# A change to a kernel

A Trainium2 kernel in Tile. Each change is traced through the code before it is run; then its result is given, and at the end why.

## The inputs

From the reference program:

~~~python
D_MODEL = 1024
BATCH = 1
SEQ = 256
DEPTH = 2
PL_DIM = 256
EPS = 1e-6
A_WIDTH = 512
A_GROUPS = 8
CONV_W = 3
SB_HEADS = 8
SB_HEAD_DIM = 64
SB_WIDTH = SB_HEADS * SB_HEAD_DIM
Q_BLOCK = 128
IN_EVEN = 3 * A_WIDTH + 3 * SB_WIDTH
MIX_EVEN = A_WIDTH + SB_WIDTH
C_WIDTH = 2048
C_GROUPS = 8
C_GROUP_DIM = C_WIDTH // C_GROUPS
CHUNK = 128
N_GROUPS = 4
EXP_PER_GROUP = 8
N_EXPERTS = N_GROUPS * EXP_PER_GROUP
TOP_K = 2
D_EXPERT = 256
N_EVEN = (DEPTH + 1) // 2
N_ODD = DEPTH // 2
kernel_name = "hybrid_conv_stickbreak_gmlp_hmoe"
_drawn_inputs = setup_inputs
def setup_inputs(seed: int = 0) -> dict:
    key = jax.random.key(seed)
    ks = jax.random.split(key, 24)
    D = D_MODEL
    return {
        "x": _nrm(ks[0], (BATCH, SEQ, D), 1.0),
        "p": _nrm(ks[1], (DEPTH, BATCH, SEQ, PL_DIM), 1.0),
        "norm_mix": _gain(ks[2], (DEPTH, D)),
        "norm_ffn": _gain(ks[3], (DEPTH, D)),
        "norm_pl": _gain(ks[4], (DEPTH, D)),
        "final_norm": _gain(ks[5], (D,)),
        "w_in_even": _nrm(ks[6], (N_EVEN, D, IN_EVEN), D ** -0.5),
        "conv_w_even": _nrm(ks[7], (N_EVEN, CONV_W, A_WIDTH), CONV_W ** -0.5),
        "w_out_even": _nrm(ks[8], (N_EVEN, MIX_EVEN, D), MIX_EVEN ** -0.5),
        "w_in_odd": _nrm(ks[9], (N_ODD, D, 2 * C_WIDTH), D ** -0.5),
        "g_v_odd": _gain(ks[10], (N_ODD, C_WIDTH)),
        "w_s_odd": _nrm(ks[11], (N_ODD, C_GROUPS, CHUNK, CHUNK), CHUNK ** -0.5),
        "b_s_odd": 1.0 + _nrm(ks[12], (N_ODD, C_GROUPS, CHUNK), 0.02),
        "w_out_odd": _nrm(ks[13], (N_ODD, C_WIDTH, D), C_WIDTH ** -0.5),
        "router_c": _nrm(ks[14], (DEPTH, D, N_GROUPS), D ** -0.5),
        "router_c_b": _nrm(ks[15], (DEPTH, N_GROUPS), 0.01),
        "router_f": _nrm(ks[16], (DEPTH, D, N_EXPERTS), D ** -0.5),
        "router_f_b": _nrm(ks[17], (DEPTH, N_EXPERTS), 0.01),
        "moe_w1": _nrm(ks[18], (DEPTH, N_EXPERTS, D, D_EXPERT), D ** -0.5),
        "moe_w3": _nrm(ks[19], (DEPTH, N_EXPERTS, D, D_EXPERT), D ** -0.5),
        "moe_w2": _nrm(ks[20], (DEPTH, N_EXPERTS, D_EXPERT, D), D_EXPERT ** -0.5),
        "w_pe": _nrm(ks[21], (DEPTH, PL_DIM, D), PL_DIM ** -0.5),
        "w_pg": _nrm(ks[22], (DEPTH, D, D), D ** -0.5),
    }
def setup_inputs(seed=0):
    import zlib
    import numpy as np
    out = dict(_drawn_inputs(seed))
    spreads = {}
    factors = {'norm_pl': 34.405,
     'final_norm': 7.271,
     'g_v_odd': 25.588,
     'b_s_odd': 17.959,
     'router_c_b': 24.66,
     'router_f_b': 3.669}
    for name, (base, spread) in spreads.items():
        noise = np.random.default_rng([zlib.crc32(name.encode()), seed]).standard_normal(out[name].shape)
        drawn = base * np.exp(spread * noise) if base else spread * noise
        out[name] = __import__('jax').numpy.asarray(drawn.astype(out[name].dtype))
    for name, factor in factors.items():
        out[name] = (out[name] * factor).astype(out[name].dtype)
    return out
~~~

## The kernel

This version passes the check below. Parts that the changes do not touch are left out, as marked.

~~~python
from contextlib import ExitStack
import concourse.bass as bass
import concourse.tile as tile
from concourse import mybir
from concourse.bass import ds
F32 = mybir.dt.float32
F32R = mybir.dt.float32r
BF16 = mybir.dt.bfloat16
I32 = mybir.dt.int32
AF = mybir.ActivationFunctionType
ALU = mybir.AluOpType
AX = mybir.AxisListType
P = 128
T = 256
D = 1024
KD = 8
EPS = 1e-6
NG = 4
EPG = 8
NE = 32
DE = 256
HEADS = 8
NEG = -1.0e30
BUFS = 14
SPARE = 4
UP_PIECES = 2
DOWN_PIECES = 2
MIX_PIECES = 1
AHEAD = 2
BIG_BUFS = 6
GROW_BUFS = 1
OVER_AT = 20
WARM = 26
EVEN_ENG = "aadada"
def body(tc, x, p, norm_mix, norm_ffn, norm_pl, final_norm,
         w_in_even, conv_w_even, w_out_even,
         w_in_odd, g_v_odd, w_s_odd, b_s_odd, w_out_odd,
         router_c, router_c_b, router_f, router_f_b,
         moe_w1, moe_w3, moe_w2, w_pe, w_pg, out, stop=None):
    nc = tc.nc
    ctx = ExitStack()
    ctx.enter_context(tc.manual_schedule())
    cp = ctx.enter_context(tc.tile_pool(name="cp", bufs=1))
    rawp = ctx.enter_context(tc.tile_pool(name="rawp", bufs=BUFS))
    bigp = ctx.enter_context(tc.tile_pool(name="bigp", bufs=BIG_BUFS))
    ap_ = ctx.enter_context(tc.tile_pool(name="actp", bufs=2))
    sp_ = ctx.enter_context(tc.tile_pool(name="smallp", bufs=2))
    pp = ctx.enter_context(tc.tile_pool(name="pp", bufs=2, space=bass.MemoryType.PSUM))
    def f(a):
        return a.bitcast(F32)
    def psum(name, tag="mm", dt=F32):
        n = 1024 if tag == "y" else 512
        return pp.tile([P, n], dt, name=name, tag=tag)
    def big(name, shape, dt=F32):
        return bigp.tile(shape, dt, name=name, tag="big")
    act_tag = {"att": "wa", "u": "wa", "sl": "wa", "ptok": "wa",
               "gt": "wb", "he": "wb",
               "hs": "wc", "yH": "wc", "gHL": "wc", "gTo": "wc",
               "rbc": "S", "rows": "ST", "grows": "ST", "jp": "S",
               "zc": "wd", "yL": "wd", "vsq": "wd", "Sov": "wd"}
    def act(name, shape, dt=F32):
        return ap_.tile(shape, dt, name=name, tag=act_tag.get(name, name),
                        bufs=1 if name == "junk" else 2)
    pairs = ("gts", "ss", "rstd", "msq")
    def small(name, shape, dt=F32):
        return sp_.tile(shape, dt, name=name, tag=name, bufs=2 if name in pairs else 1)
    loads, units = [], []
    pos = {"load": 0, "split": 0, "take": 0, "hold": 0}
    raws = {}
    done = {}
    def add_unit(srcs, eng="a", pieces=None):
        loads.append(srcs)
        width = sum(src.shape[1] * src.shape[2] for src, _ in srcs)
        units.append((width, eng, pieces or max(MIX_PIECES, len(srcs))))
    def emit_loads():
        while (pos["load"] < len(loads)
               and len(raws) + 2 * len(done) + 1 + SPARE + pos["hold"] <= BUFS):
            i = pos["load"]
            raw = rawp.tile([P, 2048], F32, name="raw", tag="raw")
            for src, o in loads[i]:
                a, b = src.shape[1], src.shape[2]
                nc.sync.dma_start(raw[:, o:o + a * b].rearrange("p (a b) -> p a b", b=b), src)
            raws[i] = raw
            pos["load"] += 1
    def split_pieces(i, apart=False):
        width, eng, pieces = units[i]
        wh = rawp.tile([P, 2048], F32R, name="wh", tag="raw")
        wl = rawp.tile([P, 2048], F32R, name="wl", tag="raw")
        raw = raws.pop(i)
        done[i] = (wh, wl)
        def hi(j):
            c = slice(j * width // pieces, (j + 1) * width // pieces)
            if eng == "a":
                nc.scalar.copy(wh[:, c], raw[:, c])
            else:
                nc.vector.tensor_copy(wh[:, c], raw[:, c])
        def lo(j):
            c = slice(j * width // pieces, (j + 1) * width // pieces)
            nc.vector.tensor_tensor(wl[:, c], raw[:, c], f(wh[:, c]), op=ALU.subtract)
        def piece(j):
            hi(j)
            lo(j)
        if apart:
            return [(lambda j=j: hi(j), lambda j=j: lo(j)) for j in range(pieces)]
        return [lambda j=j: piece(j) for j in range(pieces)]
    def ahead(n=None, between=None):
        while pos["split"] < min(pos["take"] + (AHEAD if n is None else n), len(units)):
            for i, pc in enumerate(split_pieces(pos["split"])):
                pc()
                if i == 0 and between is not None:
                    between()
                    between = None
            pos["split"] += 1
            emit_loads()
        if between is not None:
            between()
    def take(b, defer=False, keep=False):
        i = pos["take"]
        ahead(1 if defer else AHEAD + 1)
        pos["take"] += 1
        if not keep:
            for j in [j for j in done if j < i]:
                done.pop(j)
            emit_loads()
        return [w[:, 0:units[i][0]].rearrange("p (a b) -> p a b", b=b) for w in done[i]]
    def col_chunk(w, c0, parts=1, **kw):
        v = w[:, c0:c0 + 256].rearrange("(k p) n -> p k n", p=P)
        n = KD // parts
        add_unit([(v[:, i * n:(i + 1) * n, :], i * n * 256) for i in range(parts)],
                 **kw)
    def row_chunks(w, c0, eng="aa"):
        v = w[:, c0:c0 + 512].rearrange("(k p) n -> p k n", p=P)
        for k0 in (0, 4):
            add_unit([(v[:, k0:k0 + 4, :], 0)], eng[k0 // 4])
    def out_chunk(w, kt, **kw):
        add_unit([(w.rearrange("(k p) n -> p k n", p=P)[:, kt:kt + 2, :], 0)], **kw)
    def pe_chunk(li, n):
        add_unit([(w_pe[li].rearrange("(p j) n -> p j n", j=2)[:, :, n * 512:(n + 1) * 512], 0)])
    def moe_units(li):
        for e in range(NE + 1):
            if e < NE:
                for k0 in (0, 4):
                    add_unit([(w[li, e].rearrange("(p k) n -> p k n", k=KD)[:, k0:k0 + 4, :], o)
                              for w, o in ((moe_w1, 0), (moe_w3, 1024))], pieces=UP_PIECES)
            if e == NE:
                pe_chunk(li, 1)
            if e > 0:
                add_unit([(moe_w2[li, e - 1].rearrange("(p j) n -> p j n", j=2), 0)],
                         pieces=DOWN_PIECES)
# ... lines 150 to 157 left out
    EVEN_ORDER = [4, 0, 6, 2]
# ... lines 159 to 161 left out
    def layer_units(li):
        moe_units(li)
        for c0 in (0, 512):
            row_chunks(w_pg[li], c0, "da" if c0 == 0 else "aa")
    layer_units(0)
    for b in range(4):
# ... lines 168 to 170 left out
    for i in range(8):
        out_chunk(w_out_odd[0], 2 * i)
        if i < 6:
            col_chunk(w_in_odd[0], 256 * (i + 2))
    pe_chunk(1, 0)
    layer_units(1)
    def mm3(ps, xs, ws, start, stop):
        n = len(xs)
        seq = ([(x[0], w[0]) for x, w in zip(xs, ws)] + [(x[1], w[0]) for x, w in zip(xs, ws)]
               + [(x[0], w[1]) for x, w in zip(xs, ws)])
        for i, (x, w) in enumerate(seq):
            nc.tensor.matmul(ps, x, w, start=start and i == 0, stop=stop and i == 3 * n - 1)
    h = cp.tile([P, 2, D], F32, name="h")
    def gain(row):
        g = cp.tile([P, D], F32, name="grow", tag="grow", bufs=GROW_BUFS)
        nc.gpsimd.dma_start(g, row.to_broadcast([P, D]))
        return g
    grows = act("grows", [8, P])
    rows = act("rows", [28, P])
    nc.sync.dma_start(h[:, 0], x[0, 0:P, :])
    nc.scalar.dma_start(grows, norm_mix[0].rearrange("(j c) -> j c", c=P))
    nc.sync.dma_start(h[:, 1], x[0, P:T, :])
    emit_loads()
    nc.scalar.dma_start(rows[0:12, :], conv_w_even[0].rearrange("i (j c) -> (i j) c", c=P))
    nc.scalar.dma_start(rows[12:28, :], g_v_odd[0].rearrange("(j c) -> j c", c=P))
    jp = act("jp", [P, P])
    nc.gpsimd.iota(jp, pattern=[[1, P]], base=0, channel_multiplier=-1,
                   allow_small_or_imprecise_dtypes=True)
    ident = cp.tile([P, P], F32, name="ident")
    nc.vector.tensor_scalar(ident, jp, 0.0, None, op0=ALU.is_equal)
    mhalf = cp.tile([P, 2], F32, name="mhalf")
    nc.vector.memset(mhalf, -0.5)
    ident_b = cp.tile([P, P], BF16, name="ident_b")
    nc.vector.tensor_copy(ident_b, ident)
    negmask = cp.tile([P, P], BF16, name="negmask")
    nc.vector.tensor_scalar(negmask, jp, 0.0, NEG, op0=ALU.is_le, op1=ALU.mult)
    negtri = cp.tile([P, P], F32, name="negtri")
    nc.vector.tensor_scalar(negtri, jp, 0.0, -1.0, op0=ALU.is_le, op1=ALU.mult)
    negones = cp.tile([P, P], F32, name="negones")
    nc.vector.memset(negones, -1.0)
    upper_b = cp.tile([P, P], BF16, name="upper_b")
    nc.vector.tensor_scalar(upper_b, jp, 0.0, None, op0=ALU.is_gt)
    ones_b = cp.tile([P, P], BF16, name="ones_b")
    nc.vector.memset(ones_b, 1.0)
    causal = cp.tile([P, P], F32, name="causal")
    nc.vector.tensor_scalar(causal, jp, 0.0, None, op0=ALU.is_ge)
    slots = cp.tile([P, P], F32, name="slots")
    nc.gpsimd.iota(slots, pattern=[[1, P]], base=0, channel_multiplier=0,
                   allow_small_or_imprecise_dtypes=True)
    desc = cp.tile([P, 2, 8], F32, name="desc")
    nc.gpsimd.iota(desc, pattern=[[0, 2], [-1, 8]], base=8, channel_multiplier=0,
                   allow_small_or_imprecise_dtypes=True)
    gbase = cp.tile([P, 2, NG], F32, name="gbase")
    nc.gpsimd.iota(gbase, pattern=[[0, 2], [256, NG]], base=0, channel_multiplier=0,
                   allow_small_or_imprecise_dtypes=True)
    gbase_b = cp.tile([P, 2, NG], BF16, name="gbase_b")
    nc.vector.tensor_copy(gbase_b, gbase)
    gcols = cp.tile([P, 8], F32, name="gcols")
    cols = cp.tile([P, 28], F32, name="cols")
    conv_c, gv_c = 0, 12
    def make_cols(dst, src, n, warm=0):
        tpc = psum("tpc", "tp")
        for _ in range(warm):
            nc.tensor.matmul(tpc[:, 128:256], ident_b, ident_b, start=True, stop=True)
        nc.tensor.transpose(tpc[:, 0:n], src, ident[0:n, 0:n])
        nc.vector.tensor_copy(dst, tpc[:, 0:n])
    def router_operands(li):
        wr = cp.tile([P, KD, 36], F32, name=f"wr{li}", tag="wr")
        nc.gpsimd.dma_start(wr[:, :, 0:NG], router_c[li].rearrange("(k p) n -> p k n", p=P))
        nc.gpsimd.dma_start(wr[:, :, NG:36], router_f[li].rearrange("(k p) n -> p k n", p=P))
        br = cp.tile([P, 36], F32, name=f"br{li}", tag="br", bufs=2)
        nc.gpsimd.dma_start(br[:, 0:NG], router_c_b[li:li + 1, :].to_broadcast([P, NG]))
        nc.gpsimd.dma_start(br[:, NG:36], router_f_b[li:li + 1, :].to_broadcast([P, NE]))
        return wr, br
    class Norm:
        def __init__(self, g, gained=True):
            self.ss = small("ss", [P, 2, 2])
            self.g = g
            self.hg = big("hg", [P, 2, D]) if gained else None
            self.r = None
        def gained(self, tt, n):
            c = slice(n * 512, (n + 1) * 512)
            nc.vector.tensor_tensor(self.hg[:, tt, c], h[:, tt, c], self.g[:, c], op=ALU.mult)
        def square(self, tt, n):
            c = slice(n * 512, (n + 1) * 512)
            junk = act("junk", [P, 512], BF16)
            nc.scalar.activation(junk, h[:, tt, c], AF.Square, scale=1.0 / 32.0,
                                 accum_out=self.ss[:, tt, n:n + 1])
        def quarter(self, tt, n):
            self.gained(tt, n)
            self.square(tt, n)
        def rstd(self, tts=(0, 1)):
            if self.r is None:
                self.r = small("rstd", [P, 2])
            s = slice(tts[0], tts[-1] + 1)
            rstd_of(self.r[:, s], self.ss[:, s, 0], self.ss[:, s, 1])
            return self.r
        def rows(self):
            ps = psum("rb", "tp")
            for tt in range(2):
                nc.tensor.transpose(ps[:, tt * P:(tt + 1) * P],
                                    self.r[:, tt:tt + 1].to_broadcast([P, P]), ident)
            rb = act("rbc", [P, T])
            nc.vector.tensor_copy(rb, ps[:, 0:T])
            return rb
    def rstd_of(r, a, b):
        e = small("msq", [P, 2])[:, 0:a.shape[1]]
        nc.vector.scalar_tensor_tensor(e, a, EPS, b, op0=ALU.add, op1=ALU.add)
        nc.gpsimd.tensor_tensor(r, e, mhalf[:, 0:a.shape[1]], op=ALU.pow)
    def turn(norm, tt, n, hi, lo):
        tp = psum("tp", "tp")
        for j in range(4):
            k = 4 * n + j
            nc.tensor.transpose(tp[:, j * P:(j + 1) * P], norm.hg[:, tt, k * P:(k + 1) * P], ident)
        tv = tp.rearrange("p (k t) -> p k t", t=P)
        dh = hi[:, 4 * n:4 * n + 4, tt * P:(tt + 1) * P]
        nc.scalar.copy(dh, tv)
        nc.vector.tensor_tensor(lo[:, 4 * n:4 * n + 4, tt * P:(tt + 1) * P], tv, f(dh),
                                op=ALU.subtract)
    def proj_cols(xH, xL, first=False):
        wh, wl = take(256)
        ps = psum("pc")
        seqs = []
# ... lines 294 to 298 left out
        if first:
            seq = [m for i in range(3) for k in range(KD) for m in (seqs[0][i][k], seqs[1][i][k])]
        else:
            seq = [m for c in range(2) for i in range(3) for m in seqs[c][i]]
        for i, (o, w, xx) in enumerate(seq):
            st = i == 0 or (not first and i == 3 * KD)
            nc.tensor.matmul(o, w, xx, start=st, stop=True if first else i % (3 * KD) == 3 * KD - 1,
                             skip_group_check=first)
        return ps.rearrange("p (c t) -> p c t", t=T)
    def proj_rows(xH, xL, tag="mm", hook=None):
        pss = [psum("pr", tag)[:, 0:512] for _ in range(2)]
        for i in range(2):
            if i == 1 and hook is not None:
                hook()
            ahead()
            wh, wl = take(512, True)
            for tt in range(2):
                rows_part(pss[tt], xH, xL, wh, wl, i, tt, slice(0, 512))
        return pss
    def rows_part(ps, xH, xL, wh, wl, i, tt, c):
        s = slice(tt * P, (tt + 1) * P)
        mm3(ps, [(xH[:, 4 * i + k, s], xL[:, 4 * i + k, s]) for k in range(4)],
            [(wh[:, k, c], wl[:, k, c]) for k in range(4)], i == 0, i == 1)
    def out_acc(ps, ys, first, last, after=None, more=0):
        ahead(1 if last else AHEAD + 1 + more)
        wh, wl = take(D, True)
        for n in range(2):
            c = slice(n * 512, (n + 1) * 512)
            for tt in range(2):
                s = slice(tt * P, (tt + 1) * P)
                mm3(ps[tt][:, c], [(yH[:, s], yL[:, s]) for yH, yL in ys],
                    [(wh[:, j, c], wl[:, j, c]) for j in range(2)], first, last)
                if after is not None:
                    after(tt, n)
    def add_h(ps, tt, n):
        c = slice(n * 512, (n + 1) * 512)
        nc.vector.tensor_tensor(h[:, tt, c], h[:, tt, c], ps, op=ALU.add)
    def turn_plain(norm, tt, n, hT):
        tp = psum("tp", "tp")
        for j in range(4):
            k = 4 * n + j
            nc.tensor.transpose(tp[:, j * P:(j + 1) * P], norm.hg[:, tt, k * P:(k + 1) * P], ident)
        nc.scalar.copy(hT[:, 4 * n:4 * n + 4, tt * P:(tt + 1) * P],
                       tp.rearrange("p (k t) -> p k t", t=P))
    def finish_mixer(ops, ys, nxt, wr):
        hT = big("hT", [P, KD, T])
        lps = psum("lps", "mm")
        def logits(tt, n):
            for k in range(4 * n, 4 * n + 4):
                nc.tensor.matmul(lps[:, tt * 64:tt * 64 + 36], hT[:, k, tt * P:(tt + 1) * P],
                                 wr[:, k, :], start=(tt == 0 and k == 0), stop=True,
                                 skip_group_check=True)
        def after(tt, n):
            add_h(ops[tt][:, n * 512:(n + 1) * 512], tt, n)
            nxt.gained(tt, n)
            if n == 0 or tt == 0:
                nxt.square(tt, n)
            if (tt, n) == (0, 1):
                turn_plain(nxt, 0, 0, hT)
                turn_plain(nxt, 1, 0, hT)
        out_acc(ops, ys, False, True, after)
        turn_plain(nxt, 0, 1, hT)
        nxt.square(1, 1)
        nxt.rstd()
        logits(0, 0)
        logits(1, 0)
        (hi, lo), piece1 = split_pieces(pos["split"], apart=True)
        pos["split"] += 1
        hi()
        turn_plain(nxt, 1, 1, hT)
# ... lines 369 to 372 left out
    def bt(a):
        return a.unsqueeze(1).to_broadcast([P, 2, T])
    def even_mixer(norm, late_loads):
# ... lines 376 to 385 left out
        first = split_pieces(0, apart=True)
        pos["split"] = 1
        def view(a):
            return a.rearrange("p (a t) -> p a t", t=P)
# ... lines 390 to 394 left out
        first[0][0]()
        for k in range(KD):
            if k == 3:
                first[1][0]()
            nc.vector.scalar_tensor_tensor(view(xL[:, k, :]), xps[k // 2][:, k % 2],
                                           gcols[:, k:k + 1], view(f(xH[:, k, :])),
                                           op0=ALU.mult, op1=ALU.subtract)
        first[0][1]()
        first[1][1]()
        emit_loads()
        for n in range(2):
            norm.square(1, n)
        r = norm.rstd()
        late_loads()
        qk = big("qk", [P, 2, 4, T])
        ps = proj_cols(xH, xL, first=True)
        make_cols(cols, rows, 28)
        rb = norm.rows()
        nc.vector.scalar_tensor_tensor(qk[:, 0, 0:2, :], ps, 0.125, bt(rb), op0=ALU.mult,
                                       op1=ALU.mult)
        ps = proj_cols(xH, xL)
        nc.vector.scalar_tensor_tensor(qk[:, 0, 2:4, :], ps, 0.125, bt(rb), op0=ALU.mult,
                                       op1=ALU.mult)
        rb2 = act("rbc", [P, T])
        nc.vector.tensor_tensor(rb2, rb, rb, op=ALU.mult)
        for i in range(2):
            ps = proj_cols(xH, xL)
            nc.vector.tensor_tensor(qk[:, 1, 2 * i:2 * i + 2, :], ps, bt(rb), op=ALU.mult)
        vps = proj_rows(xH, xL)
        ahead()
        pT = turn_p(late["p"])
        v = big("v", [P, 2, 512])
        for tt in range(2):
            nc.scalar.activation(v[:, tt], vps[tt], AF.Copy, scale=r[:, tt:tt + 1])
        yH = big("yH", [P, 8, T], F32R)
        yL = big("yL", [P, 8, T], F32R)
        zs, sps, aTs = {}, {}, {}
        def att_z(hp):
            z = pp.tile([P, 2, 512], F32, name="z", tag="y")
            for i in range(2):
                rr = slice(i * 64, (i + 1) * 64)
                kT = qk[rr, 1, hp, :]
                qT = qk[rr, 0, hp, :]
                nc.tensor.matmul(z[:, i, 0:256], kT[:, 0:P], qT, start=True, stop=True)
                nc.tensor.matmul(z[:, i, 256:384], kT[:, P:T], qT[:, P:T], start=False, stop=True,
                                 skip_group_check=True)
                nc.tensor.matmul(z[:, i, 0:128], ident_b, negmask, start=False, stop=True,
                                 skip_group_check=True)
                nc.tensor.matmul(z[:, i, 256:384], ident_b, negmask, start=False, stop=True,
                                 skip_group_check=True)
            zs[hp] = z
        def att_soft(hps):
            for i, hp in enumerate(hps):
                zv = zs[hp][:, :, 0:384]
                sps[hp] = act("att", [P, 2, 384])
                if i == 0:
                    nc.scalar.activation(sps[hp], zv, AF.Abs)
                else:
                    nc.vector.tensor_scalar(sps[hp], zv, -1.0, None, op0=ALU.mult)
                    nc.vector.tensor_tensor(sps[hp], zv, sps[hp], op=ALU.max)
            for hp in hps:
                nc.scalar.activation(sps[hp], sps[hp], AF.Exp, scale=-1.0)
            for hp in hps:
                nc.scalar.activation(sps[hp], sps[hp], AF.Ln, bias=1.0)
            for hp in hps:
                nc.vector.scalar_tensor_tensor(sps[hp], zs[hp][:, :, 0:384], 0.0, sps[hp],
                                               op0=ALU.max, op1=ALU.add)
        def att_sum(hp):
            z, sp = zs[hp], sps[hp]
            for i in range(2):
                nc.tensor.matmul(z[:, i, 0:256], negtri, sp[:, i, 0:256], start=False, stop=True,
                                 skip_group_check=True)
                nc.tensor.matmul(z[:, i, 128:256], negones, sp[:, i, 256:384], start=False,
                                 stop=True, skip_group_check=True)
                nc.tensor.matmul(z[:, i, 256:384], negtri, sp[:, i, 256:384], start=False,
                                 stop=True, skip_group_check=True)
            nc.scalar.activation(sp, z[:, :, 0:384], AF.Exp)
            aTs[hp] = sp
        def att_av(hp):
            aT = aTs[hp]
            yb = psum("yb", "tp").rearrange("p (i t) -> p i t", t=T)
            for i in range(2):
                vs = slice(hp * P, (hp + 1) * P)
                nc.tensor.matmul(yb[:, i, :], v[:, 0, vs], aT[:, i, 0:256], start=True, stop=True)
                nc.tensor.matmul(yb[:, i, 128:256], v[:, 1, vs], aT[:, i, 256:384], start=False,
                                 stop=True, skip_group_check=True)
            for i in range(2):
                rr = slice(i * 64, (i + 1) * 64)
                nc.scalar.copy(yH[rr, 4 + hp, :], yb[rr, i, :])
                nc.vector.tensor_tensor(yL[rr, 4 + hp, :], yb[rr, i, :], f(yH[rr, 4 + hp, :]),
                                        op=ALU.subtract)
        def conv(gps, hs, i):
            zc = act("zc", [P, 2, T + 2])
            nc.vector.memset(zc[:, :, 0:2], 0.0)
            nc.vector.tensor_tensor(zc[:, :, 2:T + 2], gps, hs, op=ALU.mult)
            acc = act("hs", [P, 2, T])
            for c in range(2):
                j = 2 * i + c
                nc.vector.tensor_scalar(acc[:, c], zc[:, c, 0:T], cols[:, conv_c + j:conv_c + j + 1], None,
                                        op0=ALU.mult)
                for w in (1, 2):
                    nc.vector.scalar_tensor_tensor(acc[:, c], zc[:, c, w:T + w],
                                                   cols[:, conv_c + 4 * w + j:conv_c + 4 * w + j + 1],
                                                   acc[:, c],
                                                   op0=ALU.mult, op1=ALU.add)
            nc.vector.tensor_tensor(acc, acc, bt(rb), op=ALU.mult)
            return acc
        def conv_out(bps, acc, i):
            nc.vector.tensor_tensor(acc, bps, acc, op=ALU.mult)
            nc.scalar.copy(yH[:, 2 * i:2 * i + 2, :], acc)
            nc.vector.tensor_tensor(yL[:, 2 * i:2 * i + 2, :], acc, f(yH[:, 2 * i:2 * i + 2, :]),
                                    op=ALU.subtract)
        for i in range(2):
            pair = (2 * i, 2 * i + 1)
            for hp in pair:
                att_z(hp)
            att_soft(pair)
            hps = proj_cols(xH, xL)
            hs = act("hs", [P, 2, T])
            nc.vector.tensor_tensor(hs, hps, bt(rb2), op=ALU.mult)
            gps = proj_cols(xH, xL)
            for hp in pair:
                att_sum(hp)
            acc = conv(gps, hs, i)
            bps = proj_cols(xH, xL)
            for hp in pair:
                att_av(hp)
            conv_out(bps, acc, i)
        ops = [psum("ops", "y") for _ in range(2)]
        nxt = Norm(late["g"])
        for i, kt in enumerate(EVEN_ORDER):
            ys = [(yH[:, kt + j, :], yL[:, kt + j, :]) for j in range(2)]
            if i < 3:
                out_acc(ops, ys, i == 0, False, more=i == 2)
            if i == 3:
                lps, piece1 = finish_mixer(ops, ys, nxt, late["r"][0])
        return nxt, lps, piece1, pT
    def odd_mixer(norm, xH, xL, w_sT, b_bc, make_w_sT, g_next, ptok, wr, hook):
        rb = None
        v = [big("v0", [P, 4, 512]), big("v1", [P, 4, 512])]
        ssp = small("ssp", [P, 2, 4])
        for b in range(4):
            pss = proj_rows(xH, xL, ("mm", "y")[b % 2], hook=hook if b == 0 else None)
            if b == 0:
                r = norm.rstd()
            if b == 1:
                rb = norm.rows()
            if b == 2:
                make_w_sT()
                pT = turn_p(ptok)
            for tt in range(2):
                nc.scalar.activation(v[tt][:, b, :], pss[tt], AF.Gelu_apprx_tanh,
                                     scale=r[:, tt:tt + 1])
                sq = act("junk", [P, 512], BF16)
                nc.vector.scalar_tensor_tensor(sq, v[tt][:, b, :], 1.0 / 2048, v[tt][:, b, :],
                                               op0=ALU.mult, op1=ALU.mult,
                                               accum_out=ssp[:, tt, b:b + 1])
        def proj_u():
            ups = proj_cols(xH, xL)
            u = act("u", [P, 2, T])
            nc.vector.tensor_tensor(u, ups, bt(rb), op=ALU.mult)
            nc.scalar.activation(u, u, AF.Gelu_apprx_tanh)
            return u
        ss = small("ssv", [P, 2, 2])
        nc.vector.tensor_tensor(ss, ssp[:, :, 0:2], ssp[:, :, 2:4], op=ALU.add)
        rv = small("rv", [P, 2])
        rstd_of(rv, ss[:, :, 0], ss[:, :, 1])
# ... lines 562 to 564 left out
        def gate(i, u):
            gps = psum("gps", "tp").rearrange("p (j t) -> p j t", t=T)
            for j in range(2):
                dt = 2 * i + j
                for c in range(2):
                    vs = slice((dt % 4) * P, (dt % 4) * P + P)
                    nc.tensor.matmul(gps[:, j, c * P:(c + 1) * P], v[c][:, dt // 4, vs],
                                     wms[:, c, i, :], start=True, stop=True)
            gt = act("gt", [P, 2, T])
            for j in range(2):
                dt = 2 * i + j
                bb = b_bc[:, i, :].unsqueeze(1).to_broadcast([P, 2, P])
                nc.vector.scalar_tensor_tensor(
                    gt[:, j, :].rearrange("p (c t) -> p c t", t=P),
                    gps[:, j, :].rearrange("p (c t) -> p c t", t=P),
                    cols[:, gv_c + dt:gv_c + 1 + dt], bb, op0=ALU.mult, op1=ALU.add)
            nc.vector.tensor_tensor(gt, gt, u, op=ALU.mult)
            yH = act("yH", [P, 2, T], F32R)
            yL = act("yL", [P, 2, T], F32R)
            nc.scalar.copy(yH, gt)
            nc.vector.tensor_tensor(yL, gt, f(yH), op=ALU.subtract)
            return [(yH[:, j, :], yL[:, j, :]) for j in range(2)]
        u = proj_u()
# ... lines 588 to 591 left out
        for i in range(8):
            ys_next = gate(i + 1, u) if i < 7 else None
            if i < 7:
                out_acc(ops, ys, i == 0, False, more=i == 6)
            else:
                lps, piece1 = finish_mixer(ops, ys, nxt, wr)
            if i < 6:
# ... lines 599 to 601 left out
    def turn_p(ptok):
        pH = cp.tile([P, 2, T], F32R, name="pH", tag="pH")
        pL = cp.tile([P, 2, T], F32R, name="pL", tag="pL")
        for tt in range(2):
            tp = psum("tp", "tp")
            for k in range(2):
                nc.tensor.transpose(tp[:, k * P:(k + 1) * P], ptok[:, tt, k::2], ident)
            tv = tp[:, 0:256].rearrange("p (k t) -> p k t", t=P)
            dh = pH[:, :, tt * P:(tt + 1) * P]
            nc.scalar.copy(dh, tv)
            nc.vector.tensor_tensor(pL[:, :, tt * P:(tt + 1) * P], tv, f(dh), op=ALU.subtract)
        return pH, pL
    def embed(pT, wpe, pe, n, tt):
        pH, pL = pT
        wh, wl = wpe
        s = slice(tt * P, (tt + 1) * P)
        ps = psum("peps", "tp")
        mm3(ps, [(pH[:, j, s], pL[:, j, s]) for j in range(2)],
            [(wh[:, j, :], wl[:, j, :]) for j in range(2)], True, True)
        nc.scalar.copy(pe[:, tt, n * 512:(n + 1) * 512], ps)
    def moe(li, norm, lps, piece1, br, pT, g_next):
        hg = norm.hg
# ... lines 624 to 626 left out
        def bc(a, n):
            return a.unsqueeze(2).to_broadcast([P, 2, n])
        def first_max(vals, n, tagp):
            m = small(tagp + "m", [P, 2])
            nc.vector.tensor_reduce(m, vals, axis=AX.X, op=ALU.max)
            eq = small(tagp + "e", [P, 2, n])
            nc.vector.tensor_tensor(eq, vals, bc(m, n), op=ALU.is_equal)
            nc.vector.tensor_tensor(eq, eq, desc[:, :, 0:n], op=ALU.mult)
            fm = small(tagp + "f", [P, 2])
            nc.vector.tensor_reduce(fm, eq, axis=AX.X, op=ALU.max)
            oh = small(tagp + "o", [P, 2, n])
            nc.vector.tensor_tensor(oh, eq, bc(fm, n), op=ALU.is_equal)
            return m, oh
# ... lines 640 to 644 left out
        for tt in range(2):
            nc.vector.scalar_tensor_tensor(lg[:, tt], lps[:, tt * 64:tt * 64 + 36], r[:, tt:tt + 1],
                                           br, op0=ALU.mult, op1=ALU.add)
        wpe = take(512, True)
        embed(pT, wpe, pe, 0, 0)
        piece1[0]()
# ... lines 651 to 661 left out
        for tt in range(2):
            o = rps[:, 4 * tt:4 * tt + 4]
            nc.tensor.matmul(o, ones_b[0:1, :], gbase_b[0:1, 0, :], start=(tt == 0), stop=True,
                             skip_group_check=True)
            for a in range(tt + 1):
                nc.tensor.matmul(o, ones_b if a < tt else upper_b, Gb[:, a, :], start=False,
                                 stop=True, skip_group_check=True)
        for a in range(2):
            nc.tensor.matmul(rps[:, 8:12], ones_b, Gb[:, a, :], start=False, stop=True,
                             skip_group_check=True)
        embed(pT, wpe, pe, 0, 1)
        G = small("G", [P, 2, NG])
        nc.vector.tensor_copy(G, Gb)
        ec = small("ec", [P, 2, NG])
        nc.vector.tensor_tensor(ec, lc, bc(mc, NG), op=ALU.subtract)
        nc.scalar.activation(ec, ec, AF.Exp)
        pr = small("pr", [P, 2, NG, EPG])
        nc.vector.tensor_tensor(pr, lg[:, :, NG:36].rearrange("p a (g e) -> p a g e", e=EPG),
                                G.unsqueeze(3).to_broadcast([P, 2, NG, EPG]), op=ALU.mult)
        nc.vector.tensor_tensor(rsel, rps[:, 0:8].rearrange("p (a b) -> p a b", b=NG), G,
                                op=ALU.mult)
        nc.vector.tensor_reduce(key, rsel, axis=AX.X, op=ALU.add)
        def select(gi, tt):
            if gi not in Ss:
                Ss[gi] = act("S", [P, 2, P], F32R)
            nc.vector.tensor_scalar(Ss[gi][:, tt], slots,
                                    keys[:, tt, gi:gi + 1] if gi else key[:, tt:tt + 1], None,
                                    op0=ALU.is_equal)
        xgH = big("xgH", [P, 2, KD, P], F32R)
        xgL = big("xgL", [P, 2, KD, P], F32R)
        def gather(S, b, tag="tp"):
            gat = psum("gat", tag)
            for k in range(4):
                for tt in range(2):
                    nc.tensor.matmul(gat[:, k * P:(k + 1) * P], hg[:, tt, 4 * b + k::KD],
                                     f(S)[:, tt], start=(tt == 0), stop=(tt == 1))
            return gat[:, 0:512].rearrange("p (k t) -> p k t", t=P)
        def keep(gat, gi, b):
            ks = slice(4 * b, 4 * b + 4)
            nc.scalar.copy(xgH[:, gi % 2, ks, :], gat)
            nc.vector.tensor_tensor(xgL[:, gi % 2, ks, :], gat, f(xgH[:, gi % 2, ks, :]),
                                    op=ALU.subtract)
        select(0, 0)
        select(0, 1)
        gat0 = gather(Ss[0], 0, "y")
        gat1 = gather(Ss[0], 1, "y")
        lsel = small("lsel", [P, 2, EPG])
        nc.vector.tensor_reduce(lsel, pr.rearrange("p a g e -> p a e g"), axis=AX.X, op=ALU.add)
        m1, E1 = first_max(lsel, EPG, "f1")
        l2 = small("l2", [P, 2, EPG])
        nc.vector.scalar_tensor_tensor(l2, E1, NEG, lsel, op0=ALU.mult, op1=ALU.add)
        nc.vector.tensor_tensor(lsel, lsel, bc(m1, EPG), op=ALU.subtract)
        nc.scalar.activation(lsel, lsel, AF.Exp)
        piece1[1]()
        keep(gat0, 0, 0)
        nc.scalar.activation(small("warm", [P, 1]), mhalf[:, 0:1], AF.Silu)
        m2, E2 = first_max(l2, EPG, "f2")
        nc.vector.tensor_tensor(E1, E1, E2, op=ALU.add)
        nc.vector.tensor_tensor(lsel, lsel, E1, op=ALU.mult)
        keep(gat1, 0, 1)
        zf = small("zf", [P, 2])
        nc.vector.tensor_reduce(zf, lsel, axis=AX.X, op=ALU.add)
        zc = small("zcs", [P, 2])
        nc.vector.tensor_reduce(zc, ec, axis=AX.X, op=ALU.add)
        nc.vector.tensor_tensor(zf, zf, zc, op=ALU.mult)
        rz = small("rz", [P, 2])
# ... lines 728 to 730 left out
        comb = cp.tile([P, 2, NG * EPG + 1], F32, name="comb", tag="comb")
# ... lines 732 to 735 left out
        keys = small("keys", [P, 2, NG])
        nc.vector.tensor_tensor(keys, bc(key, NG), gbase, op=ALU.subtract)
        rk = small("rk", [P, NG])
        nc.vector.tensor_copy(rk, rps[:, 8:12])
        def up(e, half):
            gi = e // EPG
            if half == 0:
                hps[e] = psum("hps", "mm")
            wh, wl = [w.rearrange("p (w k) n -> p w k n", w=2) for w in take(DE, True)]
            mm3(hps[e].rearrange("p (w n) -> p w n", w=2),
                [(xgH[:, gi % 2, 4 * half + k, :], xgL[:, gi % 2, 4 * half + k, :])
                 for k in range(4)],
                [(wh[:, :, k, :], wl[:, :, k, :]) for k in range(4)], half == 0, half == 1)
        def gather_group(gi, b):
            keep(gather(Ss[gi], b), gi, b)
        kov = small("kov", [P, 2])
        cmi = small("cmi", [P, 1], I32)
        def beyond():
            cmax = small("cmax", [P, 1])
            nc.vector.tensor_reduce(cmax, rk, axis=AX.X, op=ALU.max)
            nc.vector.tensor_copy(cmi, cmax)
            nc.vector.tensor_tensor(rsel, gbase, G, op=ALU.mult)
            nc.vector.tensor_reduce(kov, rsel, axis=AX.X, op=ALU.add)
            nc.vector.scalar_tensor_tensor(kov, key, -128.0, kov, op0=ALU.add, op1=ALU.subtract)
        def slot_rows(S, gi, name):
            n = EPG if gi is not None else NE
            c0 = EPG * gi if gi is not None else 0
            ps = psum("sl", "tp")
            for o, c, m in ((0, c0, n), (n, NE, 1)):
# ... lines 765 to 770 left out
            nc.vector.tensor_copy(gt, ps[:, 0:n + 1])
            st = act("ST", [P, T], F32R)
            nc.scalar.copy(st, ps[:, 128:128 + T])
            return gt, st
        def scatter(st, oH, oL, tt, n):
            s = slice(tt * P, (tt + 1) * P)
            c = slice(n * 512, (n + 1) * 512)
            ps = psum("sc", "tp")
            nc.tensor.matmul(ps, st[:, s], oH[:, c], start=True, stop=False)
            nc.tensor.matmul(ps, st[:, s], oL[:, c], start=False, stop=True)
            add_h(ps, tt, n)
        def hidden(e, split=True):
            gts = state[e // EPG][0]
            sl = act("sl", [P, DE])
            nc.scalar.activation(sl, hps[e][:, 0:DE], AF.Silu, scale=gts[:, EPG:EPG + 1])
            he = act("he", [P, DE])
            nc.vector.scalar_tensor_tensor(he, sl, gts[:, e % EPG:e % EPG + 1],
                                           hps[e][:, DE:2 * DE], op0=ALU.mult, op1=ALU.mult)
            if split:
                ahead()
            return he
        def turn_hidden(he):
            tp = psum("htp", "tp")
            for j in range(2):
                nc.tensor.transpose(tp[:, j * P:(j + 1) * P], he[:, j::2], ident)
            gs = act("gHL", [P, 4, P], F32R)
            tv = tp[:, 0:256].rearrange("p (j t) -> p j t", t=P)
            nc.scalar.copy(gs[:, 0:2], tv)
            nc.vector.tensor_tensor(gs[:, 2:4], tv, f(gs[:, 0:2]), op=ALU.subtract)
            return gs[:, 0:2], gs[:, 2:4]
        def down(e, gH, gL, after=None, keep=False):
            gi = e // EPG
            if e % EPG == 0:
                ys[gi] = psum("yps", "y")
            wh, wl = take(D, True, keep)
            for n in range(2):
                c = slice(n * 512, (n + 1) * 512)
                mm3(ys[gi][:, c], [(gH[:, j, :], gL[:, j, :]) for j in range(2)],
                    [(wh[:, j, c], wl[:, j, c]) for j in range(2)],
                    e % EPG == 0, e % EPG == EPG - 1)
                if after is not None:
                    after(n)
        def group_out(gi, n, o):
            c = slice(n * 512, (n + 1) * 512)
            nc.scalar.copy(o[:, 0, c], ys[gi][:, c])
            nc.vector.tensor_tensor(o[:, 1, c], ys[gi][:, c], f(o[:, 0, c]), op=ALU.subtract)
        extra = []
        def pop():
            if extra:
                extra.pop(0)()
        def queue_in(gi):
            def c():
                state[gi] = slot_rows(Ss[gi], gi, "gts")
            extra.extend([lambda: select(gi, 0), lambda: select(gi, 1), lambda: gather_group(gi, 0),
                          lambda: gather_group(gi, 1), c])
        def queue_out(gi, o):
            st = state[gi][1]
            for n in range(2):
                for tt in range(2):
                    extra.append(lambda tt=tt, n=n: scatter(st, o[:, 0], o[:, 1], tt, n))
        def overflow():
            cnt = nc.values_load(cmi[0:1, 0:1], min_val=0, max_val=T)
            with tc.If(cnt > P):
                S = act("Sov", [P, 2, P], F32R)
# ... lines 835 to 839 left out
                for b in range(2):
                    nc.scalar.copy(xg[:, 4 * b:4 * b + 4, :], gather(S, b))
                gts, st = slot_rows(S, None, "gtso")
                with tc.For_i(0, NE, 1) as ei:
                    def whole(w, k):
                        t = rawp.tile([P, 2048], F32, name="wo", tag="raw")
                        t = t.rearrange("p (a b) -> p a b", a=k)
                        nc.sync.dma_start(t, w[li, ds(ei, 1)].rearrange(
                            "o (p k) n -> p (o k) n", k=k))
                        return t
# ... lines 850 to 855 left out
                    w2 = whole(moe_w2, 2)
                    sl = act("sl", [P, DE])
                    nc.scalar.activation(sl, hp[:, 0:DE], AF.Silu, scale=gts[:, NE:NE + 1])
                    he = act("he", [P, DE])
                    nc.vector.scalar_tensor_tensor(he, sl, gts[:, ds(ei, 1)], hp[:, DE:2 * DE],
                                                   op0=ALU.mult, op1=ALU.mult)
                    tp = psum("htp", "tp")
                    for j in range(2):
                        nc.tensor.transpose(tp[:, j * P:(j + 1) * P], he[:, j::2], ident)
                    gT = act("gTo", [P, 2, P])
                    nc.vector.tensor_copy(gT, tp[:, 0:256].rearrange("p (j t) -> p j t", t=P))
                    for n in range(2):
                        c = slice(n * 512, (n + 1) * 512)
                        yp = psum("yop", "tp")
                        for j in range(2):
                            nc.tensor.matmul(yp, gT[:, j, :], w2[:, j, c], start=(j == 0),
                                             stop=(j == 1))
                        nc.scalar.copy(ovf[:, 1, c], yp)
                    for tt in range(2):
                        for n in range(2):
# ... lines 876 to 884 left out
        state[0] = slot_rows(Ss[0], 0, "gts")
        he = {0: hidden(0, False)}
        up(1, 0)
        gHL = turn_hidden(he.pop(0))
# ... lines 889 to 893 left out
        for e in range(2, NE):
# ... lines 895 to 898 left out
            if e == OVER_AT - 1:
                pos["hold"] = 3
            if e == OVER_AT:
                overflow()
# ... lines 903 to 930 left out
        def after(n):
            c = slice(n * 512, (n + 1) * 512)
            nc.scalar.copy(oF[:, c], ys[NG - 1][:, c])
            if n == 0:
                embed(pT, wpe, pe, 1, 1)
# ... lines 936 to 938 left out
        sums = {}
# ... lines 940 to 956 left out
    def per_layer(norm, pe, xH, xL, g_next, turn_next=None):
        r = norm.r
        nxt = Norm(g_next())
        def hook0():
            for t in range(2):
                turn(norm, t, 1, xH, xL)
        def hook1():
            if turn_next is not None:
                for t in range(2):
                    turn_next(nxt, t, 0)
        def sigmoid(ps, tt, m=512):
            gt = act("gt", [P, 512])[:, 0:m]
            nc.scalar.activation(gt, ps, AF.Sigmoid, scale=r[:, tt:tt + 1])
            return gt
        def gated(gt, tt, c):
            nc.vector.tensor_tensor(gt, gt, pe[:, tt, c], op=ALU.mult)
            nc.vector.tensor_tensor(h[:, tt, c], h[:, tt, c], gt, op=ALU.add)
        def quarters(pss, n):
            gts = [sigmoid(pss[tt], tt) for tt in range(2)]
            for tt in range(2):
                gated(gts[tt], tt, slice(n * 512, (n + 1) * 512))
                nxt.quarter(tt, n)
# ... lines 979 to 995 left out
        gts = [sigmoid(pss[0], 0), sigmoid(pss[1], 1, 256)]
        def scale(tt, c, act):
            c = slice(*c)
            if act:
                nc.scalar.activation(nxt.hg[:, tt, c], nxt.hg[:, tt, c], AF.Copy,
                                     scale=rr[:, tt:tt + 1])
            else:
                nc.vector.tensor_scalar(nxt.hg[:, tt, c], nxt.hg[:, tt, c], rr[:, tt:tt + 1], None,
                                        op0=ALU.mult)
        def send(tt):
            nc.sync.dma_start(out[0, tt * P:(tt + 1) * P, :], nxt.hg[:, tt])
# ... lines 1007 to 1025 left out
    def load_p(li):
        t = act("ptok", [P, 2, 256])
        nc.gpsimd.dma_start(t, p[li, 0].rearrange("(a t) d -> t a d", t=P))
        return t
    late = {}
    def late_loads():
        late["p"] = load_p(0)
        late["r"] = router_operands(0)
        late["g"] = gain(norm_ffn[0:1, :])
# ... lines 1035 to 1037 left out
    def turn_next(nxt, tt, n):
        if not xT:
            xT["h"] = big("xTH1", [P, KD, T], F32R)
            xT["l"] = big("xTL1", [P, KD, T], F32R)
        turn(nxt, tt, n, xT["h"], xT["l"])
# ... lines 1043 to 1051 left out
    def make_w_sT():
        for g0 in (0, 4):
            tp = psum("wtp", "tp")
            for k in range(4):
                nc.tensor.transpose(tp[:, k * P:(k + 1) * P], w_raw[:, g0 + k, :], ident)
            nc.vector.tensor_tensor(w_sT[:, g0:g0 + 4, :], tp.rearrange("p (k t) -> p k t", t=P),
                                    causal.unsqueeze(1).to_broadcast([P, 4, P]), op=ALU.mult)
    def hook():
        for t in range(2):
            turn_next(norm, t, 1)
# ... lines 1062 to 1066 left out
_INS = ['x', 'p', 'norm_mix', 'norm_ffn', 'norm_pl', 'final_norm', 'w_in_even', 'conv_w_even',
        'w_out_even', 'w_in_odd', 'g_v_odd', 'w_s_odd', 'b_s_odd', 'w_out_odd', 'router_c',
        'router_c_b', 'router_f', 'router_f_b', 'moe_w1', 'moe_w3', 'moe_w2', 'w_pe', 'w_pg']
def kernel(**inputs):
# ... lines 1071 to 1075 left out
    for name in _INS:
        a = np.ascontiguousarray(inputs[name])
        arrays[f"in_{name}_dram"] = a
        args.append(nc.dram_tensor(f"in_{name}_dram", a.shape, mybir.dt.from_np(a.dtype),
                                   kind="ExternalInput").ap())
    args.append(nc.dram_tensor("out_0_dram", (1, T, D), F32, kind="ExternalOutput").ap())
# ... lines 1082 to 1086 left out
~~~

## The check

Each version is built for the chip and then run in the instruction-level simulator with its race detector on. The run must end, and the outputs must be finite and agree with the reference within bounds. A version can fail by a data race, a semaphore race, a deadlock, NaN or inf, wrong values, a read of memory that it has not written, or a refusal by the build. The simulator fills memory that was never written with NaN and refuses most reads of bytes that still belong to an earlier tile. Tile gives a tile its slot at its first write; tiles of one tag take their slots in the order in which the code first writes them, while other ready work may be reordered; a deadlock over slots is found when the kernel is built.

## Change 1, to the kernel above

~~~diff
--- before.py
+++ after.py
@@ -65,7 +65,7 @@
     def small(name, shape, dt=F32):
         return sp_.tile(shape, dt, name=name, tag=name, bufs=2 if name in pairs else 1)
     loads, units = [], []
-    pos = {"load": 0, "split": 0, "take": 0, "hold": 0}
+    pos = {"load": 0, "split": 0, "take": 0, "hold": 2}
     raws = {}
     done = {}
     def add_unit(srcs, eng="a", pieces=None):
@@ -204,10 +204,10 @@
     nc.vector.tensor_copy(ident_b, ident)
     negmask = cp.tile([P, P], BF16, name="negmask")
     nc.vector.tensor_scalar(negmask, jp, 0.0, NEG, op0=ALU.is_le, op1=ALU.mult)
-    negtri = cp.tile([P, P], F32, name="negtri")
+    negtri = cp.tile([P, P], F32R, name="negtri")
     nc.vector.tensor_scalar(negtri, jp, 0.0, -1.0, op0=ALU.is_le, op1=ALU.mult)
-    negones = cp.tile([P, P], F32, name="negones")
-    nc.vector.memset(negones, -1.0)
+    negones = cp.tile([P, P], F32R, name="negones")
+    nc.vector.tensor_scalar(negones, jp, 0.0, -1.0, op0=ALU.mult, op1=ALU.add)
     upper_b = cp.tile([P, P], BF16, name="upper_b")
     nc.vector.tensor_scalar(upper_b, jp, 0.0, None, op0=ALU.is_gt)
     ones_b = cp.tile([P, P], BF16, name="ones_b")
@@ -428,25 +428,27 @@
             nc.scalar.activation(v[:, tt], vps[tt], AF.Copy, scale=r[:, tt:tt + 1])
         yH = big("yH", [P, 8, T], F32R)
         yL = big("yL", [P, 8, T], F32R)
-        zs, sps, aTs = {}, {}, {}
+        zs, sps, xs = {}, {}, {}
+        def part(a, i, b):
+            return a[:, 256 * i:256 * i + 256] if b == 0 else a[:, 512 + 128 * i:640 + 128 * i]
         def att_z(hp):
-            z = pp.tile([P, 2, 512], F32, name="z", tag="y")
+            z = pp.tile([P, 1024], F32, name="z", tag="y")
             for i in range(2):
                 rr = slice(i * 64, (i + 1) * 64)
                 kT = qk[rr, 1, hp, :]
                 qT = qk[rr, 0, hp, :]
-                nc.tensor.matmul(z[:, i, 0:256], kT[:, 0:P], qT, start=True, stop=True)
-                nc.tensor.matmul(z[:, i, 256:384], kT[:, P:T], qT[:, P:T], start=False, stop=True,
+                nc.tensor.matmul(part(z, i, 0), kT[:, 0:P], qT, start=(i == 0), stop=True,
                                  skip_group_check=True)
-                nc.tensor.matmul(z[:, i, 0:128], ident_b, negmask, start=False, stop=True,
+                nc.tensor.matmul(part(z, i, 1), kT[:, P:T], qT[:, P:T], start=(i == 0), stop=True,
                                  skip_group_check=True)
-                nc.tensor.matmul(z[:, i, 256:384], ident_b, negmask, start=False, stop=True,
-                                 skip_group_check=True)
+                for b in range(2):
+                    nc.tensor.matmul(part(z, i, b)[:, 0:P], ident_b, negmask, start=False,
+                                     stop=True, skip_group_check=True)
             zs[hp] = z
         def att_soft(hps):
             for i, hp in enumerate(hps):
-                zv = zs[hp][:, :, 0:384]
-                sps[hp] = act("att", [P, 2, 384])
+                zv = zs[hp][:, 0:768]
+                sps[hp] = act("att", [P, 768])
                 if i == 0:
                     nc.scalar.activation(sps[hp], zv, AF.Abs)
                 else:
@@ -457,26 +459,31 @@
             for hp in hps:
                 nc.scalar.activation(sps[hp], sps[hp], AF.Ln, bias=1.0)
             for hp in hps:
-                nc.vector.scalar_tensor_tensor(sps[hp], zs[hp][:, :, 0:384], 0.0, sps[hp],
+                nc.vector.scalar_tensor_tensor(sps[hp], zs[hp][:, 0:768], 0.0, sps[hp],
                                                op0=ALU.max, op1=ALU.add)
+                x = rawp.tile([P, 2048], F32R, name="spx", tag="raw")
+                xs[hp] = [x[:, 0:768], x[:, 768:1536]]
+                nc.scalar.copy(xs[hp][0], sps[hp])
+                nc.vector.tensor_tensor(xs[hp][1], sps[hp], f(xs[hp][0]), op=ALU.subtract)
         def att_sum(hp):
-            z, sp = zs[hp], sps[hp]
-            for i in range(2):
-                nc.tensor.matmul(z[:, i, 0:256], negtri, sp[:, i, 0:256], start=False, stop=True,
+            z = zs[hp]
+            late = z[:, 0:512].rearrange("p (i t) -> p i t", t=T)[:, :, P:T]
+            for x in xs[hp]:
+                x2 = x[:, 512:768].rearrange("p (i t) -> p i t", t=P)
+                nc.tensor.matmul(z[:, 0:512], negtri, x[:, 0:512], start=False, stop=True,
                                  skip_group_check=True)
-                nc.tensor.matmul(z[:, i, 128:256], negones, sp[:, i, 256:384], start=False,
-                                 stop=True, skip_group_check=True)
-                nc.tensor.matmul(z[:, i, 256:384], negtri, sp[:, i, 256:384], start=False,
-                                 stop=True, skip_group_check=True)
-            nc.scalar.activation(sp, z[:, :, 0:384], AF.Exp)
-            aTs[hp] = sp
+                nc.tensor.matmul(late, negones, x2, start=False, stop=True,
+                                 skip_group_check=True)
+                nc.tensor.matmul(z[:, 512:768], negtri, x[:, 512:768], start=False, stop=True,
+                                 skip_group_check=True)
+            nc.scalar.activation(sps[hp], z[:, 0:768], AF.Exp)
         def att_av(hp):
-            aT = aTs[hp]
+            aT = sps[hp]
             yb = psum("yb", "tp").rearrange("p (i t) -> p i t", t=T)
             for i in range(2):
                 vs = slice(hp * P, (hp + 1) * P)
-                nc.tensor.matmul(yb[:, i, :], v[:, 0, vs], aT[:, i, 0:256], start=True, stop=True)
-                nc.tensor.matmul(yb[:, i, 128:256], v[:, 1, vs], aT[:, i, 256:384], start=False,
+                nc.tensor.matmul(yb[:, i, :], v[:, 0, vs], part(aT, i, 0), start=True, stop=True)
+                nc.tensor.matmul(yb[:, i, 128:256], v[:, 1, vs], part(aT, i, 1), start=False,
                                  stop=True, skip_group_check=True)
             for i in range(2):
                 rr = slice(i * 64, (i + 1) * 64)
@@ -520,6 +527,7 @@
             for hp in pair:
                 att_av(hp)
             conv_out(bps, acc, i)
+        pos["hold"] = 0
         ops = [psum("ops", "y") for _ in range(2)]
         nxt = Norm(late["g"])
         for i, kt in enumerate(EVEN_ORDER):
~~~

### Trace

1. The diff, hunk by hunk.
- `pos["hold"]` starts at 2; it touches the budget in `emit_loads` for tag "raw" (`BUFS = 14`).
- `negtri` and `negones` become F32R; `negones` is written by `tensor_scalar` from `jp` instead of by `memset`.
- `part` is new; `z` becomes `[P, 1024]` in tag "y", with new start flags in `att_z`.
- `att_soft`: `sps` becomes `[P, 768]`; a new tile `spx` (F32R, tag "raw") holds a high and a low part.
- `att_sum`: three F32R matmuls per part, then Exp of `z[:, 0:768]` into `sps[hp]`.
- `att_av` reads `sps[hp]` through `part`.
- `pos["hold"] = 0` after the attention loop.

2. Layout of `z`. 1024 fp32 are 4 KiB, two banks: columns 0:512 in bank A, 512:1024 in bank B. `part(a,0,0)` is 0:256, `part(a,1,0)` is 256:512, `part(a,0,1)` is 512:640, `part(a,1,1)` is 640:768. Both heads now share each bank; before, head i had bank i to itself.

3. Written-bits in `att_z`. The Trainium skill, "PSUM — Partial Sum Buffer", states that a first matmul clears the bits of its whole bank on the quadrants written, and that a later one overwrites where a bit is clear and adds where it is set. All outputs cover 128 partitions.
- i=0: start clears A and writes 0:256. Start clears B and writes 512:640. The masks add at 0:128 and 512:640.
- i=1: 256:512 and 640:768 have clear bits, so `start=False` overwrites. The masks add at 256:384 and 640:768.
No second start falls on a bank, and the scores come out as intended.

4. Row tiles in `att_z`. `rr = slice(i * 64, (i + 1) * 64)` puts `kT` and `qT` at partitions 0:64 for i=0 and 64:128 for i=1. The row position follows the operands' start partition, so these are two different row tiles. Does a bank now take writes from both? The sequence for one `hp`:
- m1 row tile 0, bank A; m2 row tile 0, bank B;
- m3 full array, bank A; m4 full array, bank B (`ident_b, negmask`);
- m5 row tile 64, bank A; m6 row tile 64, bank B; m7, m8 full array.
So m1 and m5 write bank A from different row tiles on all four quadrants, and m2 and m6 write bank B likewise. In the earlier code bank 0 saw only row tile 0 and bank 1 only row tile 64.

5. What orders m1 against m5? The same page quotes that different row tiles cannot access one bank at the same time and that software must synchronise them; it reports a collision error for such writes on one bank and quadrant. Tile gives two TensorE instructions queue order only, which suffices except across row tiles, and the prescribed form is a PSUM tile per row tile. Here one tile `z` serves both, and no printed line puts a wait between m1 and m5.

6. Do m3 and m4 separate them? They use all 128 rows and stand between the pairs. The Trainium skill, "TensorE: Matmul & The Clock Gate", states that matmuls start and end in program order, and that the drain of one overlaps the fill of the next. That orders completion; it is no statement that m1 has finished writing before m5 begins. m1, m2, m3 and m4 stream in turn before m5, so real overlap is unlikely in time, yet no semaphore rules it out. Whether a full-array matmul counts as a fence between row tiles, the Trainium skill does not say. The suspicion stays open, and it arises at the first `att_z(0)`.

7. `att_soft`. `zv = z[:, 0:768]` covers exactly the columns written in step 3, so nothing unwritten is read. Masked entries hold about -1e30: Abs gives 1e30, Exp of the negative gives 0, Ln of 1 gives 0, and max(z,0)+0 is 0. All finite. `xs[hp][0]` (0:768) is written by ScalarE and `xs[hp][1]` (768:1536) by VectorE before `att_sum` reads them; 1536:2048 is never read. PSUM is read by ScalarE and VectorE only, one PSUM input per instruction.

8. `att_sum` values. `z[:, 0:512] += negtri.T @ x[:, 0:512]`, 512 columns inside bank A, gives the within-block sums for both heads. `late` is columns 128:256 and 384:512, the later queries of each head, and `x2` is 512:640 and 640:768, key block 1 of each head; shapes `[P,2,128]` agree. The third matmul covers 512:768 in bank B. Every addressed bit is set, so each adds. High plus low reproduces `sps`. `negones` is `jp*0 + (-1)`, which is -1 for finite `jp`; 0 and -1 need no mantissa bits. Both operands are F32R tiles written as F32R by VectorE or ScalarE, with 128 output partitions and even column counts. These matmuls use the full array, so they add no row-tile pair.

9. Overwriting `sps[hp]`. The final Exp writes it after the copy and the subtract have read it; these are ordinary tile dependencies, which Tile turns into semaphores. `att_av` reads `part(aT,i,0)` against `v[:, 0]` and `part(aT,i,1)` against `v[:, 1]` into `yb[:, i, 128:256]`, which matches the layout of step 2. The `yb` start flags finish head 0 before head 1 clears the bank.

10. Slots of "raw". A load is emitted while `len(raws) + 2*len(done) + 1 + 4 + 2 <= 14`, so the counted total after a load is at most 8. `take(256)` splits up to three units: `done` reaches 3, or 4 briefly before the old unit is popped. A split raises the count by one and holds its raw tile until the split ends. Steady case: after the pop, `done` is 3 (6 slots), loads fill `raws` to 2, total 8. The next take splits one: two new tiles, 10 live, the raw tile not yet released. With two `spx` tiles that is 12 of 14. On trip i=1 the two earlier `spx` tiles were released by `att_sum` of trip 0. No slot cycle forms.

11. Is a raw tile present at each split? `raws.pop(i)` needs the load emitted. With `done` at 4 (8 slots) no load goes out, but the pop to 3 in `take` calls `emit_loads`, and `raws` refills to 2. At the start, 8 loads go out (0 to 7); the first take splits up to unit 2, leaving 5 raws. `ahead(AHEAD + 1 + more)` with `more` set occurs after `pos["hold"] = 0`. `proj_rows` uses the shallower `ahead()`. Every split finds its load. Part of `proj_cols` and the head of `even_mixer` are left out.

12. Space. `z` keeps 4 KiB; `att` keeps 3 KiB; `spx` has the existing size of its tag. No growth.

13. Weighing. Values, written-bits, reads and slots close in steps 3 and 7 to 11. The one open point is step 5: banks A and B of `z` each receive writes from row tile 0 and row tile 64 with only queue order and two full-array mask matmuls between them. If those count as separation, the version passes, and the riskiest access is then m5 with `start=(i == 0)` false, closed for values by the clear from m1. The stated rule asks for synchronisation that the printed lines do not supply, so the forecast is a PSUM bank conflict at the first `att_z`, with a pass as the close alternative.

Verdict before the run: it fails with a data race (chance of passing: 42 in 100).

### Result

The version failed with a data race.

~~~text
PsumBankConflict: PSUM bank conflict (core 0): PE WRITE(z_540) and the earlier PE WRITE(z_540) both use PSUM bank 2, partitions 0-31, and nothing orders them: the earlier instruction is PE instruction #317 and engine PE is only synchronized with PE instructions through #264. PSUM collision: two Tensor Engine matmuls from different row tiles (stationary operands at SBUF partitions 0 and 64, tiling mode 64x128) write the same PSUM bank quadrant (partitions 0-127 and 0-127) without ordering. The PE array runs different row tiles of one tiling mode concurrently; on trn2 this is NRT error 1004 (PSUM_COLLISION) at 4 or more fp32 columns per matmul and silently wrong sums at 1-2 columns.
Prior Instruction I-541 :  PE Matmult out=[dt.float32@z_540_set:[[1024, 128], [1, 256]]] in=[dt.float32@qk_228_set:[[2048, 64], [1, 256]], dt.float32@qk_228_set+1024:[[2048, 64], [1, 128]]] start_tensor_calc=True stop_tensor_calc=True tile_size=(64, 128) tile_position=(0, 0) 
Current Instruction I-545 :  PE Matmult out=[dt.float32@z_540_set+256:[[1024, 128], [1, 256]]] in=[dt.float32@qk_228_set+131072:[[2048, 64], [1, 256]], dt.float32@qk_228_set+132096:[[2048, 64], [1, 128]]] start_tensor_calc=False stop_tensor_calc=True tile_size=(64, 128) tile_position=(64, 0) 
~~~

## Trying a fix

Steps 4 and 5 of the trace found this: I-541 is m1, stationary at partition 0, and I-545 is m5, stationary at partition 64; both write PSUM bank 2 through `z_540`. Each head needs its own bank again, while the F32R split sums stay.

~~~diff
--- before.py
+++ after.py
@@ -431,14 +431,14 @@
         zs, sps, xs = {}, {}, {}
         def part(a, i, b):
-            return a[:, 256 * i:256 * i + 256] if b == 0 else a[:, 512 + 128 * i:640 + 128 * i]
+            return a[:, i, 0:256] if b == 0 else a[:, i, 256:384]
         def att_z(hp):
-            z = pp.tile([P, 1024], F32, name="z", tag="y")
+            z = pp.tile([P, 2, 512], F32, name="z", tag="y")
             for i in range(2):
                 rr = slice(i * 64, (i + 1) * 64)
                 kT = qk[rr, 1, hp, :]
                 qT = qk[rr, 0, hp, :]
-                nc.tensor.matmul(part(z, i, 0), kT[:, 0:P], qT, start=(i == 0), stop=True,
+                nc.tensor.matmul(part(z, i, 0), kT[:, 0:P], qT, start=True, stop=True,
                                  skip_group_check=True)
-                nc.tensor.matmul(part(z, i, 1), kT[:, P:T], qT[:, P:T], start=(i == 0), stop=True,
+                nc.tensor.matmul(part(z, i, 1), kT[:, P:T], qT[:, P:T], start=False, stop=True,
                                  skip_group_check=True)
                 for b in range(2):
@@ -448,6 +448,6 @@
         def att_soft(hps):
             for i, hp in enumerate(hps):
-                zv = zs[hp][:, 0:768]
-                sps[hp] = act("att", [P, 768])
+                zv = zs[hp][:, :, 0:384]
+                sps[hp] = act("att", [P, 2, 384])
                 if i == 0:
                     nc.scalar.activation(sps[hp], zv, AF.Abs)
@@ -460,22 +460,19 @@
                 nc.scalar.activation(sps[hp], sps[hp], AF.Ln, bias=1.0)
             for hp in hps:
-                nc.vector.scalar_tensor_tensor(sps[hp], zs[hp][:, 0:768], 0.0, sps[hp],
+                nc.vector.scalar_tensor_tensor(sps[hp], zs[hp][:, :, 0:384], 0.0, sps[hp],
                                                op0=ALU.max, op1=ALU.add)
                 x = rawp.tile([P, 2048], F32R, name="spx", tag="raw")
-                xs[hp] = [x[:, 0:768], x[:, 768:1536]]
+                xs[hp] = [x[:, o:o + 768].rearrange("p (i c) -> p i c", c=384) for o in (0, 768)]
                 nc.scalar.copy(xs[hp][0], sps[hp])
                 nc.vector.tensor_tensor(xs[hp][1], sps[hp], f(xs[hp][0]), op=ALU.subtract)
         def att_sum(hp):
             z = zs[hp]
-            late = z[:, 0:512].rearrange("p (i t) -> p i t", t=T)[:, :, P:T]
             for x in xs[hp]:
-                x2 = x[:, 512:768].rearrange("p (i t) -> p i t", t=P)
-                nc.tensor.matmul(z[:, 0:512], negtri, x[:, 0:512], start=False, stop=True,
-                                 skip_group_check=True)
-                nc.tensor.matmul(late, negones, x2, start=False, stop=True,
-                                 skip_group_check=True)
-                nc.tensor.matmul(z[:, 512:768], negtri, x[:, 512:768], start=False, stop=True,
-                                 skip_group_check=True)
-            nc.scalar.activation(sps[hp], z[:, 0:768], AF.Exp)
+                for i in range(2):
+                    nc.tensor.matmul(z[:, i, 0:384], negtri, x[:, i, :], start=False, stop=True,
+                                     skip_group_check=True)
+                    nc.tensor.matmul(z[:, i, 128:256], negones, x[:, i, 256:384], start=False,
+                                     stop=True, skip_group_check=True)
+            nc.scalar.activation(sps[hp], z[:, :, 0:384], AF.Exp)
         def att_av(hp):
             aT = sps[hp]
~~~

Bank i of `z` now takes score writes from row tile 64 * i alone, and the mask and sum matmuls use all 128 rows. The second block overwrites clear bits and every later write adds. Tile sizes are unchanged. The new risks are the 384-column F32R matmuls and the three-dimensional views of `spx`. These weigh less than the bank conflict. Chance of passing: 86 in 100.

The patched version passed the check.

The run confirms that the bank conflict is gone and that no slot, read or value fault lies in what the patch keeps. The packed columns of `z` and the `late` view were taken out, so their values were not tested. It was not run on a chip. The patch cures the fault and adds no wait. It gives up packing two heads into one bank: `att_sum` issues four matmuls per part instead of three. "Each head needs its own bank again" is too strong, since a wait between the writes would also order them.

## Why change 1 failed

The case turns on the rule in the Trainium skill, "PSUM — Partial Sum Buffer": different row tiles must not access one bank at the same time, and software must synchronise them. Before the change, `pp.tile([P, 2, 512], ...)` gave each head, and so each of the two row tiles, a bank of its own.

On a chip such a collision gives error 1004 at these widths, but whether these two writes overlap across the matmuls between them was not run.

The trace in hindsight. Steps 4 and 5 decided it, and both hold. The result settles step 6 for the checker: the full-array mask matmuls are no fence. For the chip that stays open.

Step 4 also names the pair m2 and m6 in bank B, which the message does not report; the patched version separates that pair too.

Steps 10 and 11 rested partly on left-out lines of `proj_cols` and `even_mixer`. The patched version keeps `spx` in tag "raw" and the `hold` of 2, and it passed, so their forecast that no slot cycle forms held in the run.

To carry over. When a change repacks a PSUM tile written by matmuls whose operands start at different partitions (here 0 and 64), map each output to its 512-column bank and its quadrants, and check that no quadrant of a bank takes writes from two row tiles of one tiling mode without a wait or an explicit drain between them. Full-array matmuls issued between them do not satisfy the race detector.
